# A change to a kernel

A Trainium2 kernel in raw Bass. Each change is traced through the code before it is run; then its result is given, and at the end why.

## The inputs

From the reference program:

~~~python
D_MODEL = 1024
BATCH = 1
SEQ = 256
DEPTH = 1
GDN_HEADS = 8
GDN_HEAD_DIM = 128
GDN_WIDTH = GDN_HEADS * GDN_HEAD_DIM
SSD_HEADS = 16
SSD_HEAD_DIM = 64
SSD_WIDTH = SSD_HEADS * SSD_HEAD_DIM
SSD_GROUPS = 2
SSD_STATE = 128
BC_WIDTH = SSD_GROUPS * SSD_STATE
MIX_WIDTH = GDN_WIDTH + SSD_WIDTH
CONV_K = 7
CHUNK = 64
N_EXPERTS = 16
EXPERT_FF = 512
EC_FACTOR = 2
EPS = 1e-6
DT_MIN = 1e-3
DT_MAX = 0.1
CONV_CH = 3 * GDN_WIDTH + SSD_WIDTH + 2 * BC_WIDTH
GATE_CH = GDN_WIDTH + SSD_WIDTH
SCALAR_CH = 4 * GDN_HEADS + 2 * SSD_HEADS
PROJ_OUT = CONV_CH + GATE_CH + SCALAR_CH
F32 = jnp.float32
DEPTH_2 = 2
BLOCK = 128
NEG = -1e30
MLA_HEADS = 8
MLA_Q_RANK = 256
MLA_KV_RANK = 128
MLA_NOPE = 64
MLA_ROPE = 32
MLA_V = 64
MLA_WIDTH = MLA_HEADS * MLA_V
ROPE_THETA = 10000.0
SWA_HEADS = 8
SWA_KV_HEADS = 2
SWA_GROUP = SWA_HEADS // SWA_KV_HEADS
SWA_HEAD_DIM = 64
SWA_WINDOW = 128
SWA_WIDTH = SWA_HEADS * SWA_HEAD_DIM
SWA_KV_WIDTH = SWA_KV_HEADS * SWA_HEAD_DIM
N_BRANCH = 3
def setup_inputs(seed=0):
    out = dict(first_inputs(seed))
    for name, value in second_inputs(seed + 1).items():
        if name != "x":
            out[name + "_2"] = value
    return out
def setup_inputs(seed=0):
    import zlib
    import numpy as np
    out = dict(_drawn_inputs(seed))
    spreads = {}
    factors = {'conv_b': 3.408,
     'gdn_norm_w': 4.728,
     'ssd_D': 5.606,
     'ssd_norm_w': 3.967,
     'norm2_w': 3.921,
     'b_ada_2': 2.773,
     'g_q_2': 8.0,
     'g_kv_2': 3.103,
     'sink_2': 28.578,
     'lam_k1_2': 8.0,
     'lam_k2_2': 19.842,
     'lam_q2_2': 2.817,
     'g_sub_2': 3.165}
    for name, (base, spread) in spreads.items():
        noise = np.random.default_rng([zlib.crc32(name.encode()), seed]).standard_normal(out[name].shape)
        drawn = base * np.exp(spread * noise) if base else spread * noise
        out[name] = __import__('jax').numpy.asarray(drawn.astype(out[name].dtype))
    for name, factor in factors.items():
        out[name] = (out[name] * factor).astype(out[name].dtype)
    return out
~~~

## The kernel

This version passes the check below. Parts that the changes do not touch are left out, as marked.

~~~python
import math
from contextlib import ExitStack
import concourse.bass as bass
from concourse import mybir
import numpy as np
P = 128
F32 = mybir.dt.float32
ALU = mybir.AluOpType
ACT = mybir.ActivationFunctionType
AX_X = mybir.AxisListType.X
EPS = 1e-6
T = 256
TT = T // P
D = 1024
DK = D // P
GH, GD = 8, 128
SH, SP_ = 16, 64
SG = 2
CONV_K = 7
CONV_CH = 3 * GH * GD + SH * SP_ + 2 * SG * P
CT = CONV_CH // P
GATE_CH = GH * GD + SH * SP_
SCAL = 4 * GH + 2 * SH
NSC = 2 * GH + 2 * SH
MIX = GATE_CH
MT = MIX // P
# ... lines 27 to 31 left out
HS, KVS, DS = 8, 2, 64
HD, DD = 4, 64
# ... lines 34 to 39 left out
BIAS_W = 3 * P
QT0, KT0, VT0, XT0, BT0, CT0 = 0, 8, 16, 24, 32, 34
# ... lines 42 to 44 left out
COLW = 512
V_N1, V_N2, V_SSD, V_GDN, V_CB = 0, 8, 16, 24, 25
# ... lines 47 to 52 left out
MODS = 3 * DK
V_GSUB = V_BADA + L2 * MODS
V_C = V_GSUB + L2
class Steps:
    def __init__(self, sem, names):
        self.sem, self.names, self.n = sem, names.split(), 0
    def at(self, name, r=0):
        return r * len(self.names) + self.names.index(name) + 1
    def one(self, name):
        due = self.names[self.n % len(self.names)]
        assert due == name, (due, name)
        self.n += 1
        return 1
# ... lines 66 to 97 left out
    far = np.zeros((P, 2 * T), np.float32)
    far[:HS, :RELS] = np.where(np.abs(rel) <= WINDOW, 0, NEG)
    return np.concatenate([cs, ex, hot, far], 1).astype(np.float32)
LAM_INIT = [0.8 - 0.6 * math.exp(-0.3 * l) for l in range(L2)]
SCALE_M = float(QK_M) ** -0.5
def stream_plan():
# ... lines 104 to 111 stand in the diff
        plan += [("w_down", e, 0, FF // P, 0, D) for e in range(g * EG, (g + 1) * EG)]
    for l in range(L2):
        for b in range(3):
            plan += [("w_in_2", l, 0, DK, c0, n) for c0, n in SECTIONS[b]]
            if b == 0:
                plan += [("w_uq_2", l, 0, RQ // P, 0, HM * QK_M), ("w_ukv_2", l, 0, RKV // P, 0, HM * (NOPE + VM))]
            plan += [("w_in_2", l, 0, DK, GATES0 + b * D + c * COLW, COLW) for c in range(2)]
            plan.append((("w_o_mla_2", "w_o_swa_2", "w_o_diff_2")[b], l, 0, BRANCH // P, 0, D))
        plan += [("w_out_2", l, 0, DK, half * COLW, COLW) for half in range(2)]
    return plan
# ... lines 122 to 124 left out
def hybrid_kernel(nc, A, out, scratch, upto=99):
    plan = stream_plan()
    ctx = ExitStack()
    with ctx:
        def sem(name):
            return ctx.enter_context(nc.semaphore(name))
        def sb(name, *dims, where=None):
            return (where or ctx).enter_context(nc.sbuf_tensor(name, [P, *dims], F32))
        bank = [ctx.enter_context(nc.psum_tensor(f"bank{i}", [P, 512], F32)) for i in range(8)]
# ... lines 134 to 136 left out
        cols = sb("cols", 4 * P)
        eye = sb("eye", P)
        small = sb("small", 64)
# ... lines 140 to 143 left out
        with ExitStack() as st:
# ... lines 145 to 148 left out
            cT = sb("cT", CT, T, where=st)
# ... lines 150 to 172 left out
            with ExitStack() as s2:
                gates = sb("gates", TT, GATE_CH, where=s2)
                knat = sb("knat", TT, GH * GD, where=s2)
            free = cT[:, VT0:BT0, :].rearrange("p a n -> p (a n)")
            def tiles(lo, n):
                return free[:, lo * P:(lo + n) * P].rearrange("p (i n) -> p i n", i=n)
            dif, ei, es, Y = ([tiles(4 * (2 * i + s), 4) for s in range(2)] for i in range(4))
            qkd, LT, X = ei, es, dif
            G = [late[s][:].rearrange("p (i n) -> p i n", i=4) for s in range(2)]
            U = [late[2 + s][:].rearrange("p (i n) -> p i n", i=4) for s in range(2)]
            US, S = [LT[s][:, 0:2] for s in range(2)], [LT[s][:, 2:4] for s in range(2)]
            QS, R = [G[s][:, 0:2] for s in range(2)], [G[s][:, 2:4] for s in range(2)]
# ... lines 185 to 191 stand in the diff
            ynat = vnat
            mixT = cT[:, 0:MT, :]
        post = ctx.enter_context(ExitStack())
        rot = sb("rot", TT, ROPE, where=post)
        g_post = sb("g_post", L2, D, where=post)
        bias = sb("bias", HS + HD, BIAS_W, where=post)
# ... lines 198 to 281 left out
        front_pe = Steps(sem("front_pe"), "cols x0 x1 x2 x3 scal cs")
        front_act = Steps(sem("front_act"), "rms n0 n1 n2 n3 n4 n5 n6 n7 beta eg ed")
        front_dve = Steps(sem("front_dve"), "cols xn0 xn1 g gc done")
# ... lines 285 to 299 left out
        NAT = [(vnat, VT0, t, q) for t in range(TT) for q in range(2)] \
            + [(xnat, XT0, t, q) for t in range(TT) for q in range(2)] \
            + [(bnat, BT0, 0, 0)] \
            + [(knat, KT0, t, q) for t in range(TT) for q in range(2)]
        gdn_pe = [Steps(sem(f"gdn_pe{s}"), "kq decay LT " + " ".join(f"P{b} X{b} Y{b}" for b in range(1, 6))
                        + " P6 Y6 u S K2 Q2 u2 o") for s in range(2)]
        gdn_dve = [Steps(sem(f"gdn_dve{s}"), "dif qkd LT G0 Y0 " + " ".join(f"G{b} Y{b}" for b in range(1, 6))
# ... lines 307 to 310 left out
        ssd_decay_pe = Steps(sem("ssd_decay_pe"), "decay")
        ssd_y_pe = Steps(sem("ssd_y_pe"), "y")
        ssd_dif_dve = Steps(sem("ssd_dif_dve"), "dif")
        ssd_tm_dve = Steps(sem("ssd_tm_dve"), "tm")
        ssdo_dve, ssdy_dve = Steps(sem("ssdo_dve"), "unit"), Steps(sem("ssdy_dve"), "state")
        ssd_act = Steps(sem("ssd_act"), "exp")
        ssdh_pe = Steps(sem("ssdh_pe"), "cb")
        ssdh_dve = Steps(sem("ssdh_dve"), "cbm")
        ssds_pe = Steps(sem("ssds_pe"), "h y")
        ssds_dve = Steps(sem("ssds_dve"), "xw")
        ssds_act = Steps(sem("ssds_act"), "h")
        ada_pe = Steps(sem("ada_pe"), "rows cols")
# ... lines 323 to 330 stand in the diff
        out_dve = Steps(sem("out_dve"), "half")
        load_moe, load_att = sem("load_moe"), sem("load_att")
        N_MOE, N_ATT = 3, 2 + 1 + 2 + 4
        pre_pe = Steps(sem("pre_pe"), "table b0 b1 b2 b3 b4 b5 b6 b7 b8 b9 b10 b11 g0 g1 g2 g3")
        pre_act = Steps(sem("pre_act"), "lam b0 b1 b2 b3 b4 b5 b6 b7 b8 b9 b10 b11")
# ... lines 336 to 362 left out
        to_act, to_dve = Steps(sem("to_act"), "t"), Steps(sem("to_dve"), "ss o")
# ... lines 364 to 367 left out
        w2_act = Steps(sem("w2_act"), "sq rms")
        w2_dve = Steps(sem("w2_dve"), "ss x")
# ... lines 370 to 420 left out
        def _(pe):
            taken = [0]
            def take(name):
                n = taken[0]
                taken[0] += 1
                got, _, _, nk, _, w = plan[n]
                assert got == name, (got, name)
                pe.wait_ge(landed[n % RING], 16 * (n // RING + 1))
                return ring[n % RING][:, 0:nk * w].rearrange("p (k n) -> p k n", k=nk)
            finished = [0]
            def block_read():
                finished[0] += 1
            def mm(o, lhsT, rhs, start=True, stop=True):
                ins = nc.tensor.matmul(o, lhsT, rhs, start=start, stop=stop)
                if finished[0]:
                    ins.then_inc(used, finished[0])
                    finished[0] = 0
                return ins
            def tr(o, i):
                return nc.tensor.transpose(o, i, eye[0:i.shape[0], 0:i.shape[0]])
# ... lines 441 to 444 left out
            last.then_inc(front_pe.sem, front_pe.one("cols"))
# ... lines 446 to 528 left out
            def q4(b, i, n=1):
                return b[:, i * P:(i + n) * P]
# ... lines 531 to 544 left out
            def ada_cols(n):
# ... lines 546 to 550 left out
                last.then_inc(ada_pe.sem, ada_pe.one("cols"))
            for r in range(GH // 2):
# ... lines 553 to 613 left out
                    last.then_inc(p_.sem, p_.one("S"))
# ... lines 615 to 617 left out
                    pe.wait_ge(a_.sem, a_.at("S", r))
# ... lines 619 to 631 left out
                for s in range(2):
                    p_, d_, a_ = gdn_pe[s], gdn_dve[s], gdn_act[s]
                    pe.wait_ge(a_.sem, a_.at("u", r))
                    pe.wait_ge(d_.sem, d_.at("u2", r))
                    for c, (f, w_) in enumerate(((0, 3), (2, 1))):
                        mm(q4(A_[s], c), qkd[s][:, 2 * c, :], U[s][:, f, :], True, False)
                        last = mm(q4(A_[s], c), qkd[s][:, 2 * c + 1, :], U[s][:, w_, :], False, True)
                    last.then_inc(p_.sem, p_.one("o"))
            for s in range(2):
                pe.wait_ge(gdn_dve[s].sem, gdn_dve[s].at("o", GH // 2 - 1))
            for gi in range(SG):
                for c in range(TT):
                    last = mm(q4(bank[0], 2 * gi + c), cT[:, BT0 + gi, c * P:(c + 1) * P], cT[:, CT0 + gi, c * P:(c + 1) * P])
            last.then_inc(ssdh_pe.sem, 1)
            def ssd_decay(u):
                c, gi, half = u // 4, u // 2 % 2, u % 2
                if u >= 2:
                    pe.wait_ge(ssd_dif_dve.sem, ssd_dif_dve.at("dif", u - 2))
                for d in range(2):
                    for j in range(4):
                        col = 2 * GH + d * SH + gi * 8 + half * 4 + j
# ... lines 653 to 658 stand in the diff
                c, gi, half = u // 4, u // 2 % 2, u % 2
                b = u % 2
                v, sd = u // 2, u // 2 % 2
                if u % 2 == 0:
                    pe.wait_ge(ssds_dve.sem, ssds_dve.at("xw"))
                    if v:
                        pe.wait_ge(ssdy_dve.sem, v)
                    mm(bank[7][:], bnat[:, sd, v // 2 * P:(v // 2 + 1) * P], xw[v]).then_inc(ssds_pe.sem, ssds_pe.one("h"))
                else:
# ... lines 668 to 673 stand in the diff
                for j in range(4):
                    h = gi * 8 + half * 4 + j
                    for d in range(2):
# ... lines 677 to 707 stand in the diff
                for j in range(4):
                    k, t = 2 * b + j // 2, j % 2
                    last = tr(q4(bank[b], j), xn2[:, t, k * P:(k + 1) * P])
                last.then_inc(rt_pe.sem, rt_pe.one(f"x{b}"))
            pe.wait_ge(rt_act.sem, rt_act.at("n3"))
# ... lines 713 to 718 left out
            for t in range(TT):
                last = tr(bank[5][0:NE, t * P:(t + 1) * P], aff[:, t, :])
            last.then_inc(rt_pe.sem, rt_pe.one("affT"))
            pe.wait_ge(rt_dve.sem, rt_dve.at("mask"))
            for t in range(TT):
                last = tr(bank[4][:, t * NE:(t + 1) * NE], seqs[0:NE, t * P:(t + 1) * P])
# ... lines 725 to 805 left out
            for l in range(L2):
# ... lines 807 to 813 left out
                for b in range(3):
# ... lines 815 to 838 left out
                    if b == 0:
# ... lines 840 to 864 left out
                        for i in range(8):
                            src = qm if i < 4 else kf
# ... lines 867 to 871 left out
                            last.then_inc(tq_pe.sem, tq_pe.one("bank"))
# ... lines 873 to 937 left out
                        last.then_inc(ot_pe.sem, ot_pe.one("bank"))
# ... lines 939 to 952 left out
                    last.then_inc(yt_pe.sem, yt_pe.one("bank"))
# ... lines 954 to 963 left out
        def _(act):
            n_chain = [0]
            def link(ins):
                n_chain[0] += 1
                ins.then_inc(act_chain, 1)
                act.wait_ge(act_chain, n_chain[0])
            def f(o, i, fn, scale=1.0, bias=0.0, **kw):
                return nc.scalar.activation(o, i, fn, scale=scale, bias=bias, **kw)
            for i, (name, at, lo, n) in enumerate(ROW_LOADS):
                act.dma_start(rows[at % P:at % P + n, at // P, :], A[name + "_rows"][lo:lo + n, :]).then_inc(load_rows, 16)
            for dst, name in ((brow, "dtb"), (arow, "alog"), (drow, "ssd_D")):
                lo = 0
                for part in (A[name] if isinstance(A[name], list) else [A[name]]):
                    n = part.shape[-1]
                    act.dma_start(dst[:, lo:lo + n], part.to_broadcast([P, n])).then_inc(load_small, 16)
# ... lines 979 to 985 left out
            rms(small[:, 0:2], small[:, 2:4], D).then_inc(front_act.sem, front_act.one("rms"))
            act.wait_ge(front_dve.sem, front_dve.at("cols"))
# ... lines 988 to 992 left out
            f(ccol[:], cols[:, V_C:V_C + DK], ACT.Silu).then_inc(c_ready, 1)
# ... lines 994 to 996 left out
            f(beta[:], scal[:, :, 0:2 * GH], ACT.Sigmoid).then_inc(front_act.sem, front_act.one("beta"))
# ... lines 998 to 1001 left out
            f(sl[:], sa[:], ACT.Ln, bias=1.0).then_inc(front_sl, 1)
            def conv_silu(n):
# ... lines 1004 to 1007 left out
                f(cT[:, n, :], acc[:, n % 4, :], ACT.Silu).then_inc(conv_out.sem, 1)
            act.wait_ge(margins, 1)
            for n in range(CT):
# ... lines 1011 to 1018 left out
                f(acc[:, i, :], raw[:, i, 0:T], ACT.Identity, scale=cols[:, V_CW + n:V_CW + n + 1],
                  bias=cols[:, V_CB + n:V_CB + n + 1]).then_inc(conv_tap0.sem, 1)
                if n == 2:
                    act.wait_ge(front_dve.sem, front_dve.at("gc"))
                    f(eg[:], gc[:], ACT.Exp).then_inc(front_act.sem, front_act.one("eg"))
                    f(ed[:], ed[:], ACT.Exp).then_inc(front_act.sem, front_act.one("ed"))
# ... lines 1025 to 1028 left out
            def gate_out(n):
                for t in range(TT):
                    act.wait_ge(gate_pe.sem, 2 * n + t + 1)
                    f(gates[:, t, n * COLW:(n + 1) * COLW], bank[4 + t][:], ACT.Silu).then_inc(gate_act.sem, 1)
# ... lines 1033 to 1039 left out
            def inverse_norm(i):
# ... lines 1041 to 1043 left out
                f(ntmp[:, i % 2, :], ntmp[:, i % 2, :], ACT.Exp, scale=-0.5).then_inc(norm_act.sem, 1)
            def nat_copy(i):
# ... lines 1046 to 1051 left out
                f(o, v, ACT.Copy).then_inc(nat_out.sem, 1)
# ... lines 1053 to 1069 left out
            for r in range(GH // 2):
# ... lines 1071 to 1073 left out
                for s, h, p_, d_, a_, o_ in each():
                    act.wait_ge(d_.sem, d_.at("dif", r))
                    f(dif[s][:], dif[s][:], ACT.Exp).then_inc(a_.sem, a_.one("E"))
                for b in range(1, 6):
# ... lines 1078 to 1081 left out
                    if b <= 3:
# ... lines 1083 to 1086 left out
                        f(ntmp[:, n % 2, :], bank[6][:], ACT.Copy).then_inc(ada_act.sem, ada_act.one("rows"))
                for s, h, p_, d_, a_, o_ in each():
                    act.wait_ge(p_.sem, p_.at("Y6", r))
                    f(Y[s][:], bank[2 + 3 * s][:].rearrange("p (i n) -> p i n", i=4), ACT.Copy
                      ).then_inc(a_.sem, a_.one("Y6"))
                for s, h, p_, d_, a_, o_ in each():
                    act.wait_ge(p_.sem, p_.at("u", r))
                    for i in range(2):
                        last = f(U[s][:, i, :], bank[6 + s][:, i * P:(i + 1) * P], ACT.Copy,
                                 scale=beta[:, i, i * GH + h:i * GH + h + 1])
                    last.then_inc(a_.sem, a_.one("u"))
                for s, h, p_, d_, a_, o_ in each():
                    act.wait_ge(p_.sem, p_.at("S", r))
                    f(S[s][:], bank[6 + s][:, 2 * P:4 * P].rearrange("p (i n) -> p i n", i=2), ACT.Copy
                      ).then_inc(a_.sem, a_.one("S"))
                for s, h, p_, d_, a_, o_ in each():
                    act.wait_ge(p_.sem, p_.at("Q2", r))
                    for i, (c, d) in enumerate(((1, 0), (0, 1))):
# ... lines 1105 to 1132 stand in the diff
            rms(small[:, 0:2], small[:, 2:4], D).then_inc(rt_act.sem, rt_act.one("rms"))
            for b in range(4):
                act.wait_ge(rt_pe.sem, rt_pe.at(f"x{b}"))
                for j in range(2):
                    k = 2 * b + j
                    last = f(xT[:, k, :], bank[b][:, j * T:(j + 1) * T], ACT.Copy, scale=cols[:, V_N2 + k:V_N2 + k + 1])
                last.then_inc(rt_act.sem, rt_act.one(f"n{b}"))
            act.wait_ge(rt_dve.sem, rt_dve.at("max"))
            f(aff[:], aff[:], ACT.Exp).then_inc(rt_act.sem, rt_act.one("exp"))
            act.wait_ge(rt_pe.sem, rt_pe.at("affT"))
            f(affT[0:NE, :], bank[5][0:NE, 0:T], ACT.Copy).then_inc(rt_act.sem, rt_act.one("affT"))
            for k in range(DK):
                act.wait_ge(gat_pe.sem, k + 1)
                f(xsT[:, k, :], bank[k % 4][:], ACT.Copy, scale=cols[:, V_N2 + k:V_N2 + k + 1]).then_inc(gat_act.sem, 1)
            act.wait_ge(pre_dve.sem, pre_dve.at("lam"))
            f(lsum[:], lsum[:], ACT.Exp).then_inc(pre_act.sem, pre_act.one("lam"))
            for h in range(HS + HD):
                act.wait_ge(pre_pe.sem, pre_pe.at(f"b{h}"))
                f(bias[:, h, :], bank[h % 2][:, 0:BIAS_W], ACT.Copy).then_inc(pre_act.sem, pre_act.one(f"b{h}"))
            for gi in range(NE // EG):
# ... lines 1153 to 1157 left out
                f(hidT[:, gi % 2, :], bank[2][:], ACT.Copy).then_inc(ex_act.sem, ex_act.one("hT"))
                act.wait_ge(ex_pe.sem, ex_pe.at("y1", gi))
                f(ysb[:, gi, 512:1024], bank[5][:], ACT.Copy).then_inc(ex_act.sem, ex_act.one("y1"))
# ... lines 1161 to 1163 left out
            rms(small[:, 0:2], small[:, 2:4], D).then_inc(cmb_act.sem, cmb_act.one("rms"))
# ... lines 1165 to 1170 left out
            for l in range(L2):
# ... lines 1172 to 1174 left out
                rms(small[:, 0:2], small[:, 2:4], D).then_inc(ln_act.sem, ln_act.one("rms"))
                for i in range(4):
                    act.wait_ge(ln_pe.sem, ln_pe.at(f"x{i}", l))
                    for j in range(2):
                        k = 2 * i + j
                        last = f(xT[:, k, :], bank[i][:, j * T:(j + 1) * T], ACT.Identity, scale=s_col[:, l, k:k + 1],
                                 bias=modc[:, l * MODS + k:l * MODS + k + 1])
                    last.then_inc(ln_act.sem, ln_act.one(f"n{i}"))
                for b in range(3):
# ... lines 1184 to 1186 left out
                    for s_i, section in enumerate(proj_jobs(b)):
                        for job in section:
                            do_job(job)
                        if b == 0 and s_i == 0:
                            act.wait_ge(pj_act.sem, pj_act.n)
                            for t in range(TT):
                                for i, (lo, n) in enumerate(((0, RQ), (RQ, RKV))):
                                    last = f(tmp[:, 0, 0:n], cqkv[:, t, lo:lo + n], ACT.Square,
                                             accum_out=stat3[:, 2 * i + t:2 * i + t + 1])
# ... lines 1196 to 1198 left out
                            f(stat3[:, 4:8], stat3[:, 4:8], ACT.Exp, scale=-0.5).then_inc(mp_act.sem, mp_act.one("rms"))
                    if b == 0:
# ... lines 1201 to 1212 left out
                        for i in range(8):
                            act.wait_ge(tq_pe.sem, 8 * l + i + 1)
                            dst = qmT if i < 4 else kmT
                            f(dst[0:QK_M, 2 * (i % 4):2 * (i % 4) + 2, :], bank[i % 4][0:QK_M, :].rearrange("p (a n) -> p a n", a=2),
                              ACT.Copy).then_inc(tq_act.sem, tq_act.one("bank"))
                    def token_extras(t):
                        r = 2 * n_b + t
                        if b == 1:
                            act.wait_ge(un_max.sem, 8 * n_b + 4 * t + 4)
                            f(smx[:, t, :], smx[:, t, :], ACT.Exp).then_inc(to_act.sem, to_act.one("t"))
                        elif b == 2:
                            act.wait_ge(to_dve.sem, to_dve.at("ss", r))
                            link(f(rr[:, t, 0:HD], rr[:, t, 0:HD], ACT.Ln, scale=1.0 / (2 * DD), bias=EPS))
                            f(rr[:, t, 0:HD], rr[:, t, 0:HD], ACT.Exp, scale=-0.5).then_inc(to_act.sem, to_act.one("t"))
                    for it in range(UNITS + 1):
                        if it < UNITS:
# ... lines 1229 to 1234 left out
                            for m in range(2):
                                src = bank[u % 2][:, m * T:(m + 1) * T] if b == 0 else prob[:, u % 2, m, :]
                                last = f(prob[:, u % 2, m, :], src, ACT.Exp, scale=SCALE_M if b == 0 else 1.0,
                                         bias=nmx[:, u % 2, m:m + 1], accum_out=ssum[:, t, 2 * i + m:2 * i + m + 1])
# ... lines 1239 to 1247 left out
                        if it >= 1:
# ... lines 1249 to 1253 left out
                            f(probT[:, u % 2, 0:w_], bank[2 + u % 2][:, 0:w_], ACT.Copy).then_inc(un_pT.sem, un_pT.one("unit"))
# ... lines 1255 to 1257 left out
                    for i in range(2):
                        act.wait_ge(ot_pe.sem, 2 * n_b + i + 1)
                        f(oT[:, 2 * i:2 * i + 2, :], bank[4 + i][:].rearrange("p (a n) -> p a n", a=2), ACT.Copy,
                          scale=g_sub[:, l:l + 1] if b == 2 else 1.0).then_inc(ot_act.sem, ot_act.one("bank"))
# ... lines 1262 to 1264 left out
                      ).then_inc(yt_act.sem, yt_act.one("bank"))
# ... lines 1266 to 1270 left out
                f(stat3[:, 14:16], stat3[:, 8:10], ACT.Identity, bias=0.0).then_inc(w2_act.sem, w2_act.one("sq"))
                act.wait_ge(w2_dve.sem, w2_dve.at("ss", l))
                rms(stat3[:, 12:14], stat3[:, 12:14], D).then_inc(w2_act.sem, w2_act.one("rms"))
        @block.vector
        def _(dve):
            n_chain = [0]
            def link(ins):
                n_chain[0] += 1
                ins.then_inc(dve_chain, 1)
                dve.wait_ge(dve_chain, n_chain[0])
# ... lines 1281 to 1284 left out
            dve.wait_ge(front_pe.sem, front_pe.at("cols"))
            for i, n in enumerate(ROWS_IN):
                last = nc.vector.tensor_copy(cols[:, i * P:i * P + n], bank[7][:, i * P:i * P + n])
            last.then_inc(front_dve.sem, front_dve.one("cols"))
# ... lines 1289 to 1295 left out
            tt(sz[:], scal[:, :, 2 * GH:SCAL], brow[:].unsqueeze(1).to_broadcast(both), ALU.add).then_inc(front_sz, 1)
# ... lines 1297 to 1328 left out
            for r in range(GH // 2):
# ... lines 1330 to 1361 left out
                for b in range(1, LEVELS):
# ... lines 1363 to 1368 left out
                    if 2 <= b <= 4:
                        n = 3 * r + b - 2
                        dve.wait_ge(ada_pe.sem, ada_pe.at("cols", n))
                        nc.vector.tensor_copy(modc[:, 4 * n:4 * n + 4], bank[7][:, 0:4]).then_inc(ada_dve.sem, ada_dve.one("cols"))
# ... lines 1373 to 1391 left out
                for s, h, p_, d_, a_, o_ in each():
                    dve.wait_ge(p_.sem, p_.at("u2", r))
                    for i, (c, d) in enumerate(((1, 0), (0, 1))):
                        last = ts(U[s][:, 2 + i, :], bank[2 + 3 * s][:, i * P:(i + 1) * P],
                                  beta[:, c, d * GH + h:d * GH + h + 1], None, ALU.mult)
                    last.then_inc(d_.sem, d_.one("u2"))
                for s, h, p_, d_, a_, o_ in each():
                    dve.wait_ge(p_.sem, p_.at("o", r))
                    dve.wait_ge(a_.sem, a_.at("Q2", r))
                    tt(onat[:, :, h * GD:(h + 1) * GD], bank[3 * s][:, 0:2 * P].rearrange("p (c n) -> p c n", c=TT),
                       QS[s][:], ALU.add).then_inc(d_.sem, d_.one("o"))
            dve.wait_ge(ssdh_pe.sem, 1)
            cbv = bank[0][:].rearrange("p (a n) -> p a n", a=4)
            for s in range(2):
                dve.wait_ge(gdn_dve[s].sem, gdn_dve[s].at("o", GH // 2 - 1))
            for d in range(2):
                last = tt(cbm[:].rearrange("p g c d n -> p (g c) d n")[:, :, d], cbv,
                          TRI["fw" if d == 0 else "bw"].unsqueeze(1).to_broadcast([P, 4, P]), ALU.mult)
            link(last)
            def ssd_dif(u):
                c, gi, half = u // 4, u // 2 % 2, u % 2
                dve.wait_ge(ssd_decay_pe.sem, ssd_decay_pe.at("decay", u))
                for d in range(2):
                    col = 2 * GH + d * SH + gi * 8 + half * 4
                    last = tt(df[u % 2][:, d], bank[1 + 2 * (u % 2) + d][:].rearrange("p (a n) -> p a n", a=4),
                              gc[:, c, col:col + 4].unsqueeze(2).to_broadcast([P, 4, P]), ALU.subtract)
                link(last)
                ts(df[u % 2], df[u % 2], 0.0, None, ALU.min).then_inc(ssd_dif_dve.sem, ssd_dif_dve.one("dif"))
            def ssd_out(u):
                c, h0 = u // 4, u // 2 % 2 * 8 + u % 2 * 4
                yv = ynat[:, c, h0 * SP_:(h0 + 4) * SP_].rearrange("p (h n) -> p h n", h=4)
                xv = xnat[:, c, h0 * SP_:(h0 + 4) * SP_].rearrange("p (h n) -> p h n", h=4)
                link(tt(yv, xv, drow[:, h0:h0 + 4].unsqueeze(2).to_broadcast([P, 4, SP_]), ALU.mult))
                dve.wait_ge(ssd_y_pe.sem, ssd_y_pe.at("y", u))
                tt(yv, yv, bank[5 + u % 2][:, 0:4 * SP_].rearrange("p (h n) -> p h n", h=4), ALU.add
                   ).then_inc(ssdo_dve.sem, ssdo_dve.one("unit"))
            ssd_dif(0)
            for v in range(4):
                gi, c = v // 2, v % 2
                col = 2 * GH + c * SH + gi * 8
                last = tt(xw[v].rearrange("p (h n) -> p h n", h=8),
                          xnat[:, c, gi * 512:(gi + 1) * 512].rearrange("p (h n) -> p h n", h=8),
                          dted[:, c, col:col + 8].unsqueeze(2).to_broadcast([P, 8, SP_]), ALU.mult)
            last.then_inc(ssds_dve.sem, ssds_dve.one("xw"))
            for u in range(8):
# ... lines 1437 to 1442 left out
                for d in range(2):
                    for j in range(4):
                        col = 2 * GH + d * SH + gi * 8 + half * 4 + j
                        last = stt(out=tm[u % 2][:, d, j, :], in0=df[u % 2][:, d, j, :], scalar=dt[:, c, col:col + 1],
                                   in1=cbm[:, gi, c, d, :], op0=ALU.mult, op1=ALU.mult)
                last.then_inc(ssd_tm_dve.sem, ssd_tm_dve.one("tm"))
                if u:
                    ssd_out(u - 1)
                if u % 2:
                    v = u // 2
                    gi, c2 = v // 2, 1 - v % 2
                    col = 2 * GH + v % 2 * SH + gi * 8
                    dve.wait_ge(ssds_pe.sem, ssds_pe.at("y", v))
                    tt(yint[v][:].rearrange("p (h n) -> p h n", h=8), bank[7][:].rearrange("p (h n) -> p h n", h=8),
                       eg[:, c2, col:col + 8].unsqueeze(2).to_broadcast([P, 8, SP_]), ALU.mult
                       ).then_inc(ssdy_dve.sem, ssdy_dve.one("state"))
            ssd_out(7)
            dve.wait_ge(ssdo_dve.sem, 8)
            dve.wait_ge(ssdy_dve.sem, 4)
            for v in range(4):
# ... lines 1463 to 1495 stand in the diff
                    v = xres[:, t, half * COLW:(half + 1) * COLW]
                    last = tt(v, v, bank[4 + 2 * half + t][:], ALU.add)
                last.then_inc(out_dve.sem, 1)
            dve.wait_ge(rt_act.sem, rt_act.at("rms"))
            for t in range(TT):
                last = ts(xn2[:, t, :], xres[:, t, :], small[:, 2 + t:3 + t], None, ALU.mult)
# ... lines 1502 to 1506 left out
            link(nc.vector.tensor_reduce(stat[:, 0:2], lg, AX_X, ALU.max))
            tt(aff[:], lg, stat[:, 0:2].unsqueeze(2).to_broadcast(te), ALU.subtract).then_inc(rt_dve.sem, rt_dve.one("max"))
            dve.wait_ge(rt_act.sem, rt_act.at("exp"))
            link(nc.vector.tensor_reduce(stat[:, 2:4], aff[:], AX_X, ALU.add))
            link(nc.vector.reciprocal(stat[:, 4:6], stat[:, 2:4]))
            tt(aff[:], aff[:], stat[:, 4:6].unsqueeze(2).to_broadcast(te), ALU.mult).then_inc(rt_dve.sem, rt_dve.one("aff"))
            dve.wait_ge(rt_act.sem, rt_act.at("affT"))
            src = affT
            for i in range(CAP // 8):
# ... lines 1516 to 1518 left out
                src = dst
# ... lines 1520 to 1538 left out
            nc.vector.tensor_reduce(lsum[:].rearrange("p a l -> p (a l)"), lam[:, 0:2].rearrange("p a l n -> p (a l) n"),
                                    AX_X, ALU.add).then_inc(pre_dve.sem, pre_dve.one("lam"))
# ... lines 1541 to 1592 left out
            for l in range(L2):
# ... lines 1594 to 1597 left out
                for b in range(3):
# ... lines 1599 to 1643 left out
                    def differ(u):
                        t, i = u // 4, u % 4
                        dve.wait_ge(un_exp.sem, 8 * n_b + u + 1)
                        r_ = ssum[:, t, 2 * i:2 * i + 2]
# ... lines 1648 to 1653 left out
                    def token_out(t):
# ... lines 1655 to 1659 left out
                        if b == 2:
                            link(nc.vector.tensor_copy(o, bank[4 + t][:]))
                            link(tt(tmp[:, 0, :], o, o, ALU.mult))
                            nc.vector.tensor_reduce(rr[:, t, 0:HD], tmp[:, 0, :].rearrange("p (h n) -> p h n", h=HD), AX_X, ALU.add
                                                    ).then_inc(to_dve.sem, to_dve.one("ss"))
# ... lines 1665 to 1667 left out
                        else:
# ... lines 1669 to 1671 left out
                            nc.vector.reciprocal(rr[:, t, :], ssum[:, t, :]).then_inc(to_dve.sem, to_dve.one("ss"))
                            dve.wait_ge(to_dve.sem, to_dve.at("ss", 2 * n_b + t))
# ... lines 1674 to 1685 left out
                    for i in range(4):
                        t, half = i // 2, i % 2
                        dve.wait_ge(bo_pe.sem, 4 * n_b + i + 1)
                        v, gv = y[:, t, half * 512:(half + 1) * 512], gs[:, t, half * 512:(half + 1) * 512]
# ... lines 1690 to 1695 left out
                dve.wait_ge(w2_act.sem, w2_act.at("sq", l))
                tt(stat3[:, 12:14], stat3[:, 8:10], stat3[:, 10:12], ALU.add).then_inc(w2_dve.sem, w2_dve.one("ss"))
# ... lines 1698 to 1706 left out
        def _(pool):
            n_chain = [0]
            def link(ins):
                n_chain[0] += 1
                ins.then_inc(pool_chain, 1)
                pool.wait_ge(pool_chain, n_chain[0])
            prod = late[0][:].rearrange("p (a n) -> p a n", a=2)
            for n in conv_mine(True):
                pool.wait_ge(conv_tap0.sem, n + 1)
                for j in range(1, CONV_K):
                    link(nc.gpsimd.tensor_scalar(prod[:, j % 2], raw[:, n % 4, j:j + T], tap(n, j), None, ALU.mult))
                    ins = nc.gpsimd.tensor_tensor(acc[:, n % 4, :], acc[:, n % 4, :], prod[:, j % 2], ALU.add)
# ... lines 1719 to 1722 left out
            for r in range(GH // 2):
                for s in range(2):
                    a_, o_, p_, d_ = gdn_act[s], gdn_pool[s], gdn_pe[s], gdn_dve[s]
                    pool.wait_ge(a_.sem, a_.at("E", r))
                    for dst, m, step in ((ei, "incl", "ei"), (es, "strict", "es")):
                        nc.gpsimd.tensor_tensor(dst[s][:].rearrange("p (c d) n -> p c (d n)", c=TT),
# ... lines 1729 to 1734 stand in the diff
                pool.dma_start(o, i).then_inc(load_moe, 16)
            for o, i in [(rel_c[:], A["att"][:, 64:]), (relb[0:BUCKETS, :], A["rel_bias_2"]),
                         (rot[:], A["att"][:, 0:TT * ROPE].rearrange("p (t n) -> p t n", t=TT)),
                         (g_post[:], A["g_post_2"].unsqueeze(0).to_broadcast([P, L2, D])),
                         (sink[:], A["sink_2"].unsqueeze(0).to_broadcast([P, L2, HS]))] \
                    + [(lam[:, i], A[f"lam_{n}_2"].unsqueeze(0).to_broadcast([P, L2, DD]))
                       for i, n in enumerate(("q1", "q2", "k1", "k2"))]:
# ... lines 1742 to 1751 left out
_INS = ["x", "norm1_w", "w_in", "conv_w", "conv_b", "gdn_A_log", "gdn_dt_bias", "gdn_norm_w", "ssd_A_log",
        "ssd_dt_bias", "ssd_D", "ssd_norm_w", "w_out", "norm2_w", "w_router", "w_gate", "w_up", "w_down",
# ... lines 1754 to 1779 left out
~~~

## The check

Each version is built for the chip and then run in the instruction-level simulator with its race detector on. The run must end, and the outputs must be finite and agree with the reference within bounds. A version can fail by a data race, a semaphore race, a deadlock, NaN or inf, wrong values, a read of memory that it has not written, or a refusal by the build. The simulator fills memory that was never written with NaN and refuses most reads of bytes that still belong to an earlier tile. The race detector takes semaphore waits and drains, with what follows from them, as order. Queue order serves between TensorE's matmuls and transposes, except in the row-tile case below; on another engine it does not order a compute instruction's write after an earlier compute instruction's read, whatever the distance. It also counts as data races, when nothing orders them, two engines on one PSUM bank and 32-partition quadrant, reads included; two matmuls from different row tiles of one tiling mode into one bank and quadrant; and two Pool instructions in which different Q7 cores both read or both write the same 16 partitions, the cores being counted from each operand's start partition. A wait on an engine's compute instruction covers its earlier compute instructions. Most reads of SBUF or PSUM bytes last written under another tensor's name are refused, padding included.

## Change 1, to the kernel above

~~~diff
--- before.py
+++ after.py
@@ -104,8 +104,8 @@
     plan = [("w_in", 0, 0, DK, n * COLW, COLW) for n in range((CONV_CH + GATE_CH) // COLW)]
     for l in range(L2):
         plan += [("w_ada_2", l, 0, DK, n * COLW, COLW) for n in range(3 * D // COLW)]
-    for half in range(2):
-        plan += [("w_out", 0, k, DK, half * COLW, COLW) for k in range(0, MT, DK)]
+    for k in range(0, MT, DK):
+        plan += [("w_out", 0, k, DK, half * COLW, COLW) for half in range(2)]
     for g in range(NE // EG):
         for e in range(g * EG, (g + 1) * EG, 2):
             plan += [(w, e + i, 0, DK, 0, FF) for w in ("w_gate", "w_up") for i in range(2)]
@@ -185,7 +185,7 @@
             cbm = tiles(0, 8).rearrange("p (g c d) n -> p g c d n", g=SG, c=TT)
             df = [t.rearrange("p (d j) n -> p d j n", d=2) for t in (tiles(8, 8), tri[:, 6:14, :])]
             tm = [t.rearrange("p (d j) n -> p d j n", d=2) for t in (tiles(16, 8), tri[:, 14:22, :])]
-            xw = [cT[:, 2 * i:2 * i + 2, :].rearrange("p a n -> p (a n)") for i in range(4)]
+            xw = [cT[:, KT0 + 2 * i:KT0 + 2 * i + 2, :].rearrange("p a n -> p (a n)") for i in range(4)]
             hst = [free[:, (24 + 4 * i) * P:(28 + 4 * i) * P] for i in range(2)]
             yint = late
             onat = knat
@@ -323,8 +323,9 @@
         ada_act = Steps(sem("ada_act"), "rows")
         ada_dve = Steps(sem("ada_dve"), "cols")
         c_ready = sem("c_ready")
-        mix_act = Steps(sem("mix_act"), "sq rs")
-        mix_dve = Steps(sem("mix_dve"), "ss mixed")
+        mix_act = Steps(sem("mix_act"), "gdn ssd")
+        mix_gdn, mix_ssd = Steps(sem("mix_gdn"), "mixed"), Steps(sem("mix_ssd"), "mixed")
+        mix_sums = Steps(sem("mix_sums"), "ssd")
         mixT_pe = Steps(sem("mixT_pe"), "bank")
         mixT_act = Steps(sem("mixT_act"), "bank")
         out_pe = Steps(sem("out_pe"), "half")
@@ -653,6 +654,17 @@
                         last = mm(q4(bank[1 + 2 * (u % 2) + d], j), g[:, c, col:col + 1].to_broadcast([P, P]),
                                   TRI["fw" if d == 0 else "bw"])
                 last.then_inc(ssd_decay_pe.sem, ssd_decay_pe.one("decay"))
+            def mix_transposes(i, b):
+                if i == 0:
+                    pe.wait_ge(mix_gdn.sem, 1)
+                if i == 4:
+                    pe.wait_ge(mix_ssd.sem, 1)
+                if i:
+                    pe.wait_ge(mixT_act.sem, i if i < 4 else max(4, i - 3))
+                for j in range(4):
+                    m, t = 2 * i + j // 2, j % 2
+                    last = tr(q4(b, j), gates[:, t, m * P:(m + 1) * P])
+                last.then_inc(mixT_pe.sem, 1)
             ssd_decay(0)
             ssd_decay(1)
             for u in range(8):
@@ -668,6 +680,8 @@
                     pe.wait_ge(ssds_act.sem, v + 1)
                     mm(bank[7][:], cT[:, CT0 + v // 2, (1 - sd) * P:(2 - sd) * P], hst[v % 2]
                        ).then_inc(ssds_pe.sem, ssds_pe.one("y"))
+                if u + 2 < 8:
+                    ssd_decay(u + 2)
                 pe.wait_ge(ssd_tm_dve.sem, ssd_tm_dve.at("tm", u))
                 if u >= 2:
                     pe.wait_ge(ssdo_dve.sem, u - 1)
@@ -677,31 +691,25 @@
                         last = mm(bank[5 + b][:, j * SP_:(j + 1) * SP_], tm[b][:, d, j, :], xnat[:, c, h * SP_:(h + 1) * SP_],
                                   d == 0, d == 1)
                 last.then_inc(ssd_y_pe.sem, ssd_y_pe.one("y"))
-                if u + 2 < 8:
-                    ssd_decay(u + 2)
-            pe.wait_ge(mix_dve.sem, mix_dve.at("mixed", 1))
-            for i in range(8):
-                if i >= 4:
-                    pe.wait_ge(mixT_act.sem, i - 3)
-                for j in range(4):
-                    m, t = 2 * i + j // 2, j % 2
-                    last = tr(q4(bank[i % 4], j), gates[:, t, m * P:(m + 1) * P])
-                last.then_inc(mixT_pe.sem, 1)
-            pe.wait_ge(mixT_act.sem, 8)
-            for half in range(2):
-                ws = [take("w_out")]
-                for k8 in range(2):
-                    if k8:
-                        ws.append(take("w_out"))
+                if u >= 4:
+                    mix_transposes(u - 4, bank[0])
+            pe.wait_ge(ssdo_dve.sem, 8)
+            pe.wait_ge(ssdy_dve.sem, 4)
+            for k8 in range(2):
+                if k8:
+                    for i in range(4, 8):
+                        mix_transposes(i, bank[i % 4])
+                pe.wait_ge(mixT_act.sem, 4 * k8 + 4)
+                for half in range(2):
+                    w = take("w_out")
                     for t in range(TT):
                         for k in range(DK):
-                            m = 8 * k8 + k
-                            last = mm(bank[4 + 2 * half + t][:], mixT[:, m, t * P:(t + 1) * P], ws[k8][:, k, :],
+                            m = DK * k8 + k
+                            last = mm(bank[4 + 2 * half + t][:], mixT[:, m, t * P:(t + 1) * P], w[:, k, :],
                                       m == 0, m == MT - 1)
-                    if k8 == 0:
-                        block_read()
-                last.then_inc(out_pe.sem, 1)
-                block_read()
+                    if k8:
+                        last.then_inc(out_pe.sem, 1)
+                    block_read()
             for b in range(4):
                 if b == 0:
                     pe.wait_ge(rt_dve.sem, rt_dve.at("xn"))
@@ -1105,28 +1113,42 @@
                         last = f(QS[s][:, c, :], bank[6 + s][:, i * P:(i + 1) * P], ACT.Copy,
                                  scale=eg[:, c, d * GH + h:d * GH + h + 1])
                     last.then_inc(a_.sem, a_.one("Q2"))
+            for s in range(2):
+                act.wait_ge(gdn_dve[s].sem, gdn_dve[s].at("o", GH // 2 - 1))
+            for t in range(TT):
+                for h in range(GH):
+                    last = f(cT[:, h, t * P:(t + 1) * P], onat[:, t, h * GD:(h + 1) * GD], ACT.Square,
+                             accum_out=small[:, 8 + t * GH + h:9 + t * GH + h])
+            link(last)
+            r_ = small[:, 8:8 + TT * GH]
+            link(f(r_, r_, ACT.Ln, scale=1.0 / GD, bias=EPS))
+            f(r_, r_, ACT.Exp, scale=-0.5).then_inc(mix_act.sem, mix_act.one("gdn"))
+            def mix_copy(i):
+                act.wait_ge(mixT_pe.sem, i + 1)
+                b = bank[i % 4 if i >= 4 else 0]
+                if i < 4:
+                    f(mixT[:, 2 * i:2 * i + 2, :], b[:].rearrange("p (a n) -> p a n", a=2), ACT.Copy,
+                      scale=cols[:, V_GDN:V_GDN + 1]).then_inc(mixT_act.sem, 1)
+                else:
+                    for j in range(2):
+                        v = V_SSD + 2 * (i - 4) + j
+                        last = f(mixT[:, 2 * i + j, :], b[:, j * T:(j + 1) * T], ACT.Copy, scale=cols[:, v:v + 1])
+                    last.then_inc(mixT_act.sem, 1)
             for u in range(8):
                 act.wait_ge(ssd_dif_dve.sem, ssd_dif_dve.at("dif", u))
                 f(df[u % 2], df[u % 2], ACT.Exp).then_inc(ssd_act.sem, 1)
                 if u % 2 == 0:
                     act.wait_ge(ssds_pe.sem, ssds_pe.at("h", u // 2))
                     f(hst[u // 2 % 2], bank[7][:], ACT.Copy).then_inc(ssds_act.sem, 1)
-            for half in range(2):
-                n = GH if half == 0 else SG
-                act.wait_ge(mix_dve.sem, mix_dve.at("ss", half))
-                r_ = small[:, 8:8 + TT * n]
-                link(f(r_, r_, ACT.Ln, scale=1.0 / (MIX // 2 // n), bias=EPS))
-                f(r_, r_, ACT.Exp, scale=-0.5).then_inc(mix_act.sem, 1)
-            for i in range(8):
-                act.wait_ge(mixT_pe.sem, i + 1)
-                if i < 4:
-                    f(mixT[:, 2 * i:2 * i + 2, :], bank[i % 4][:].rearrange("p (a n) -> p a n", a=2), ACT.Copy,
-                      scale=cols[:, V_GDN:V_GDN + 1]).then_inc(mixT_act.sem, 1)
-                else:
-                    for j in range(2):
-                        v = V_SSD + 2 * (i - 4) + j
-                        last = f(mixT[:, 2 * i + j, :], bank[i % 4][:, j * T:(j + 1) * T], ACT.Copy, scale=cols[:, v:v + 1])
-                    last.then_inc(mixT_act.sem, 1)
+                if u >= 5:
+                    mix_copy(u - 5)
+            mix_copy(3)
+            act.wait_ge(mix_sums.sem, 1)
+            r_ = small[:, 24:24 + TT * SG]
+            link(f(r_, r_, ACT.Ln, scale=1.0 / (MIX // 2 // SG), bias=EPS))
+            f(r_, r_, ACT.Exp, scale=-0.5).then_inc(mix_act.sem, mix_act.one("ssd"))
+            for i in range(4, 8):
+                mix_copy(i)
             act.wait_ge(out_dve.sem, 2)
             for t in range(TT):
                 link(f(xn2[:, t, :], xres[:, t, :], ACT.Square, accum_out=small[:, t:t + 1]))
@@ -1411,6 +1433,8 @@
             def ssd_dif(u):
                 c, gi, half = u // 4, u // 2 % 2, u % 2
                 dve.wait_ge(ssd_decay_pe.sem, ssd_decay_pe.at("decay", u))
+                if u >= 2:
+                    dve.wait_ge(ssd_tm_dve.sem, ssd_tm_dve.at("tm", u - 2))
                 for d in range(2):
                     col = 2 * GH + d * SH + gi * 8 + half * 4
                     last = tt(df[u % 2][:, d], bank[1 + 2 * (u % 2) + d][:].rearrange("p (a n) -> p a n", a=4),
@@ -1463,33 +1487,19 @@
                 yv = ynat[:, 1 - v % 2, v // 2 * 512:(v // 2 + 1) * 512]
                 last = tt(yv, yv, yint[v][:], ALU.add)
             link(last)
-            sq = cT[:, 0:TT * 4, :].rearrange("p (c a) n -> p c (a n)", c=TT)
-            for half, (src, n) in enumerate(((onat, GH), (ynat, SG))):
-                lo = half * (MIX // 2)
-                w = MIX // 2 // n
-                gv = gates[:, :, lo:lo + MIX // 2]
-                if half:
-                    link(tt(src[:], src[:], gv, ALU.mult))
-                for s in range(2):
-                    dve.wait_ge(gdn_pe[s].sem, gdn_pe[s].at("o", GH // 2 - 1))
-                link(tt(sq, src[:], src[:], ALU.mult))
-                if half:
-                    dve.wait_ge(mix_dve.sem, mix_dve.at("mixed", 0))
-                r_ = small[:, 8:8 + TT * n]
-                nc.vector.tensor_reduce(r_, sq.rearrange("p c (h n) -> p (c h) n", h=n), AX_X, ALU.add
-                                        ).then_inc(mix_dve.sem, mix_dve.one("ss"))
-                dve.wait_ge(mix_act.sem, half + 1)
-                rv = r_.unsqueeze(2).to_broadcast([P, TT * n, w])
-                gh = gv.rearrange("p c (h n) -> p c h n", h=n)
-                sh = src[:].rearrange("p c (h n) -> p (c h) n", h=n)
-                if half == 0:
-                    link(tt(sh, sh, rv, ALU.mult))
-                    tt(gv, gv, src[:], ALU.mult).then_inc(mix_dve.sem, mix_dve.one("mixed"))
-                else:
-                    for c in range(TT):
-                        last = tt(gh[:, c], src[:, c].rearrange("p (h n) -> p h n", h=n),
-                                  small[:, 8 + c * n:8 + (c + 1) * n].unsqueeze(2).to_broadcast([P, n, w]), ALU.mult)
-                    last.then_inc(mix_dve.sem, mix_dve.one("mixed"))
+            sq = cT[:, KT0:KT0 + DK, :].rearrange("p (c a) n -> p c (a n)", c=TT)
+            gv = gates[:, :, MIX // 2:MIX]
+            w = MIX // 2 // SG
+            link(tt(ynat[:], ynat[:], gv, ALU.mult))
+            link(tt(sq, ynat[:], ynat[:], ALU.mult))
+            r_ = small[:, 24:24 + TT * SG]
+            nc.vector.tensor_reduce(r_, sq.rearrange("p c (h n) -> p (c h) n", h=SG), AX_X, ALU.add
+                                    ).then_inc(mix_sums.sem, mix_sums.one("ssd"))
+            dve.wait_ge(mix_act.sem, mix_act.at("ssd"))
+            for c in range(TT):
+                last = tt(gv[:, c].rearrange("p (h n) -> p h n", h=SG), ynat[:, c].rearrange("p (h n) -> p h n", h=SG),
+                          r_[:, c * SG:(c + 1) * SG].unsqueeze(2).to_broadcast([P, SG, w]), ALU.mult)
+            last.then_inc(mix_ssd.sem, mix_ssd.one("mixed"))
             for half in range(2):
                 dve.wait_ge(out_pe.sem, half + 1)
                 for t in range(TT):
@@ -1729,6 +1739,13 @@
                                                 dif[s][:].rearrange("p (c d) n -> p c (d n)", c=TT),
                                                 TRI[m].rearrange("p d n -> p (d n)").unsqueeze(1).to_broadcast([P, TT, 2 * P]),
                                                 ALU.mult).then_inc(o_.sem, o_.one(step))
+            pool.wait_ge(mix_act.sem, mix_act.at("gdn"))
+            for c in range(TT):
+                o = onat[:, c].rearrange("p (h n) -> p h n", h=GH)
+                link(nc.gpsimd.tensor_tensor(o, o, small[:, 8 + c * GH:8 + (c + 1) * GH].unsqueeze(2).to_broadcast([P, GH, GD]),
+                                             ALU.mult))
+            gv = gates[:, :, 0:MIX // 2]
+            nc.gpsimd.tensor_tensor(gv, gv, onat[:], ALU.mult).then_inc(mix_gdn.sem, mix_gdn.one("mixed"))
             pool.wait_ge(out_dve.sem, 2)
             for o, i in ((w_r[:], A["w_router"][0].rearrange("(k p) e -> p k e", p=P)), (slots[:], A["slots"]),
                          (f_norm[:], A["final_norm_w"].rearrange("(l d) -> l d", l=1).to_broadcast([P, D]))):
~~~

### Trace

1. The hunks, in order.
- `stream_plan`: the four `w_out` blocks now run k=0 (half 0, 1), then k=8 (half 0, 1).
- `xw` moves from `cT[:, 0:8]` to `cT[:, 8:16]` (KT0 = 8).
- `mix_act` is renamed "gdn ssd". `mix_dve` goes; `mix_gdn`, `mix_ssd`, `mix_sums` come.
- PE: `mix_transposes` is new. `ssd_decay(u + 2)` moves ahead of the `tm` wait. Transposes 0..3 run at u=4..7 through bank 0, 4..7 on banks 0..3. The out projection loops k8 outside half, on banks 4..7.
- ACT: 16 Squares into `cT[:, 0:8]` with sums in `small[:, 8:24]`; `mix_copy`; the ssd statistics in `small[:, 24:28]`.
- DVE: `ssd_dif` gains a wait on tm u-2. The gdn half of the mix leaves DVE; the ssd half uses `cT[:, 8:16]` as `sq`.
- Pool: scales `onat` and multiplies it into `gates[:, :, 0:1024]`.

2. Weight order. Does each `take` get the right block? The PE loop takes at (k8, half) = (0,0), (0,1), (1,0), (1,1), and the plan gives k=0 half 0, k=0 half 1, k=8 half 0, k=8 half 1. `m = DK * k8 + k` gives 0..7, then 8..15. `block_read()` follows each block, and the next `mm` carries the `used` increment, so four takes give four releases. Only one block is held at a time, where the old code held two, so the ring is under less pressure.

3. Accumulation. Bank `4 + 2 * half + t` gives 4,5 and 6,7, one group per bank. `m == 0` starts it and `m == MT - 1` = 15 stops it. Between k8=0 and k8=1 the transposes go to banks 0..3, so no start clears bits in 4..7 (the Trainium skill limits a `first_mm` to its own 2 KiB bank). All four groups stay open in separate banks.

4. Are banks 4..7 free at k8=0? Bank 4 was last read by `ssd_dif` (odd u), 5 and 6 by `ssd_out`, 7 by the `yint` product on DVE and by the `hst` copy on ACT. `pe.wait_ge(ssdo_dve.sem, 8)` and `pe.wait_ge(ssdy_dve.sem, 4)` cover the DVE reads. The `hst` copies precede `pe.wait_ge(ssds_act.sem, v + 1)`, which reaches 4 at u=7.

5. Bank 0 at u=4. Its last reader is the DVE `cbm` product, ended by `link(last)` before any tm. PE has passed `ssd_tm_dve.at("tm", 4)` by then, so that read is done. i=1 waits `mixT_act` 1, i=2 waits 2, i=3 waits 3; each is the copy out of bank 0 by ACT. i=4 waits max(4,1)=4, so the copy of i=3 is out. i=5, 6, 7 wait 4 and use banks 1, 2, 3, whose dif reads lie before `ssdo_dve` 8. The ACT side picks `bank[i % 4 if i >= 4 else 0]`, the same banks.

6. Moved decay. At trip u, `ssd_decay(u + 2)` waits dif u, which is increment u+1 of the `ts`; the PSUM reads ahead of it are closed by `link(last)`. So banks 1,2 or 3,4 may be overwritten. What did the old place also protect? Decay u+2 came after tm u, which ordered the DVE write of `df[u % 2]` after the reads of tm u. The queue does not order that. The new `dve.wait_ge(ssd_tm_dve.sem, ssd_tm_dve.at("tm", u - 2))` does: dif(2) waits 1, dif(7) waits 6. It comes before the `df` write. Does it block itself? tm u-2 belongs to an earlier trip than dif(u), whichever of trips u-1 or u issues it (the call is in omitted lines). tm reads `df` after Exp, so the ACT access to `df` is covered by the data flow, though the wait for Exp is also omitted.

7. Deadlock over u=4..7. PE at u=4 waits `mix_gdn` 1: Pool needs `mix_act` 1, and ACT needs only gdn "o" for that, before its u loop. ACT at u=5 does Exp(5), whose decay 5 is issued at PE trip 3, then `mix_copy(0)` waiting `mixT_pe` 1 from PE trip 4. PE trip 5 waits `mixT_act` 1 at its end. ACT u=6 wants h of v=3, which opens PE trip 6, after PE trip 5 is released by the copy of ACT u=5. Then `mix_copy(1)` wants `mixT_pe` 2 from trip 5. PE trip 7 opens with `ssds_act` 4, given in ACT u=6, and ends waiting `mixT_act` 3, given in ACT u=7. `mix_copy(3)` follows `mixT_pe` 4. DVE needs y(7), issued in PE trip 7 ahead of transposes 3. ACT then waits `mix_sums`, which needs DVE only, and DVE waits `mix_act` 2. PE i=4 waits `mix_ssd` after its k8=0 matmuls. There is no cycle.

8. ACT Squares. They write `cT[:, 0:8]`, the query region. The wait on both `gdn_dve` "o" at the last r covers the earlier DVE writes of `onat`, and through `p_.at("o", r)` the PE reads of Q. The sums go to column 8 + 8t + h, and Pool reads `small[:, 8 + c * GH:...]` with the same order. Ln uses 1/GD = 1/128, equal to the old 1024/8. `link(last)` and the next link order Ln and Exp.

9. Pool. `mix_act` "gdn" is behind the Squares, so `onat` may be rewritten; the `gates` writes are earlier ACT work and are covered too. Each `onat` product is linked before the `gates` product reads it, and both ends start at partition 0, so each Q7 core stays in its own partitions. No operand is in PSUM.

10. `xw` at `cT[:, 8:16]`. DVE writes it after waiting gdn "o" from PE, past every chunk-loop K read. `sq` overwrites it after `ssds_pe` "y" of v=3, which follows h of v=3. `mix_copy(4..7)` writes `mixT[:, 8:16]` after `mix_sums`, whose reduce has read `sq`. `mix_copy(0..3)` writes columns 0..7, where only the linked Squares were; `xw` no longer lives there.

11. The removed DVE waits. The old wait on gdn "o" guarded `sq`; DVE has already passed the same PE values in its r loop. The old wait on "mixed" 0 guarded shared `small` columns; now 8:24 and 24:28 are disjoint, inside 64. Other users of columns 24:28 may sit in omitted lines and are not guessed at. The ssd product reads and then writes `gates[:, :, 1024:2048]`, the first read linked, disjoint from the Pool half.

12. Tail. `out_pe` reaches 1 after half 0 (banks 4, 5) and 2 after half 1. DVE reads 4, 5 while PE writes 6, 7, which are different banks. The later transposes into banks 0..3 come after `mixT_act` 8.

13. Weighing. No printed place leaves an access unordered, a count short or a value changed. The riskiest is the `df` rewrite once decay moved ahead of tm, closed by the new `dve.wait_ge(ssd_tm_dve.sem, ...)`; next is bank 0 shared by transposes and copies, closed by the `mixT_act` waits. The forecast is a pass, with the remaining doubt in omitted lines.

Verdict before the run: it passes the check (chance of passing: 87 in 100).

### Result

The version passed the check.

## Why change 1 passed

A near version failed with a data race:

~~~text
RaceCondition: Single-core race (core 0)
WRITE(cT) without proper synchronization with prior op READ(cT) which is DVE instruction #438, but this WRITE is only synchronized with DVE instructions through #436.
Prior Instruction I-6905 : DVE TensorScalarPtr wait:S[ssd_act]>=1 out=[dt.float32@cT_set+6144:[[9216, 128], [1, 128]]] in=[dt.float32@cT_set+5120:[[9216, 128], [1, 128]], dt.float32@dt_set+16:[[96, 128], [1, 1]], dt.float32@cT_set+4096:[[9216, 128], [1, 128]]] op0=AluOpType.mult reverse0=False op1=AluOpType.mult reverse1=False apply_transpose=False is_tensor_scalar_addr=False is_scalar_tensor_tensor=True is_tensor_tensor_scan=False negate_second_output=False 
[cut]
~~~

From that version to this one:

~~~diff
--- before.py
+++ after.py
@@ -1434,4 +1434,6 @@
                 c, gi, half = u // 4, u // 2 % 2, u % 2
                 dve.wait_ge(ssd_decay_pe.sem, ssd_decay_pe.at("decay", u))
+                if u >= 2:
+                    dve.wait_ge(ssd_tm_dve.sem, ssd_tm_dve.at("tm", u - 2))
                 for d in range(2):
                     col = 2 * GH + d * SH + gi * 8 + half * 4
~~~

The exposed place is `df`. The diff moves `ssd_decay(u + 2)` on PE from after the y matmuls, hence after `pe.wait_ge(ssd_tm_dve.sem, ssd_tm_dve.at("tm", u))`, to before that wait. In the kernel above, DVE's wait on decay u therefore implied that tm u-2 had finished reading `df[u % 2]`. After the move it implies no such thing. The added `dve.wait_ge(ssd_tm_dve.sem, ssd_tm_dve.at("tm", u - 2))` puts the order back: dif(2) waits for 1, dif(7) for 6.

The near version lacks just those two lines. Its message names a DVE read of `cT_set+5120`, with output at `cT_set+6144` and a second input at `cT_set+4096`. `free` starts at 16 × 256 = 4096, so these are `df[0]`, `tm[0]` and `cbm`; `dt_set+16` is column `2 * GH`. The reader is the first product of tm(0). The write is cut off, but is likely the `tt` of ssd_dif(2) into `df[0]`.

The rule comes from the check and the message: outside TensorE, queue order does not order a compute instruction's write after an earlier compute instruction's read on that engine. What an unordered version would do on a chip is not run.

The trace in hindsight. The forecast was right. Step 6 decided it: it asked what the old place of the decay had protected, and closed the `df` rewrite with the line that the near version lacks.

Step 2 is false in "Only one block is held at a time, where the old code held two". The old loop called `block_read()` after k8 = 0, before the second `take`, so the first mm of k8 = 1 released the first block: one at a time there too. Its four takes and four releases are right.

Step 6 left the Exp wait before tm to omitted lines; the message prints `wait:S[ssd_act]>=1` on that product, which settles it in the near version. Step 11's doubt about other users of `small` columns 24 to 27 is settled for the simulator by the pass.

To carry over. When a producer's instructions are moved ahead of a wait on another engine, list which buffer rewrites on that other engine were ordered only through this wait, same-engine write after read included, and look for a new wait that covers each.
